# A change to a kernel

A Trainium2 kernel in Tile for eight cores. Each change is traced through the code before it is run; then its result is given, and at the end why.

## The inputs

From the reference program:

~~~python
D_MODEL = 2048
BATCH = 1
SEQ = 256
DEPTH = 2
CHUNK = 64
MIX_A = D_MODEL
MIX_B = D_MODEL
MIX = MIX_A + MIX_B
H_A = 8
DV_A = MIX_A // H_A
DK_A = DV_A // 2
QK_A = H_A * DK_A
H_B = 8
DB = MIX_B // H_B
CONV_W = 4
LRU_C = 8.0
EPS = 1e-6
SEG_SIZES = [2 * QK_A, MIX_A, MIX_A, MIX_A, H_A, H_A, MIX_B, MIX_B]
SPLIT_AT = [int(s) for s in np.cumsum(SEG_SIZES)[:-1]]
N_IN = int(sum(SEG_SIZES))
kernel_name = "hymba_style_mlstm_rglru_trunk"
_drawn_inputs = setup_float32
def setup_float32(seed: int = 0) -> dict:
    key = jax.random.key(0)
    ks = jax.random.split(key, 20)
    f32 = jnp.float32
    n = lambda k, shp: jax.random.normal(k, shp, f32)
    u_lam = jax.random.uniform(ks[13], (DEPTH, MIX_B), f32, 0.9, 0.999)
    s_lam = u_lam ** (1.0 / LRU_C)
    return {
        "x": n(ks[0], (BATCH, SEQ, D_MODEL)),
        "norm_g": 1.0 + 0.02 * n(ks[1], (DEPTH, D_MODEL)),
        "w_in": n(ks[2], (DEPTH, D_MODEL, N_IN)) * (D_MODEL ** -0.5),
        "i_bias": 0.1 * n(ks[3], (DEPTH, H_A)),
        "f_bias": jnp.linspace(3.0, 6.0, H_A, dtype=f32)[None, :] + 0.1 * n(ks[4], (DEPTH, H_A)),
        "qk_conv": n(ks[5], (DEPTH, CONV_W, 2 * QK_A)) * (CONV_W ** -0.5),
        "head_norm_g": 1.0 + 0.02 * n(ks[6], (DEPTH, MIX_A)),
        "lru_conv_w": n(ks[7], (DEPTH, CONV_W, MIX_B)) * (CONV_W ** -0.5),
        "lru_conv_b": 0.02 * n(ks[8], (DEPTH, MIX_B)),
        "w_a": n(ks[9], (DEPTH, H_B, DB, DB)) * (DB ** -0.5),
        "b_a": 0.02 * n(ks[10], (DEPTH, MIX_B)),
        "w_x": n(ks[11], (DEPTH, H_B, DB, DB)) * (DB ** -0.5),
        "b_x": 0.02 * n(ks[12], (DEPTH, MIX_B)),
        "lam": jnp.log(s_lam) - jnp.log1p(-s_lam),
        "w_out": n(ks[14], (DEPTH, MIX, D_MODEL)) * (MIX ** -0.5),
        "final_g": 1.0 + 0.02 * n(ks[15], (D_MODEL,)),
    }
def setup_float32(seed=0):
    import zlib
    import numpy as np
    out = dict(_drawn_inputs(seed))
    spreads = {}
    factors = {'i_bias': 27.637, 'head_norm_g': 4.782, 'b_a': 64.0, 'b_x': 39.946, 'final_g': 7.561}
    for name, (base, spread) in spreads.items():
        noise = np.random.default_rng([zlib.crc32(name.encode()), seed]).standard_normal(out[name].shape)
        drawn = base * np.exp(spread * noise) if base else spread * noise
        out[name] = __import__('jax').numpy.asarray(drawn.astype(out[name].dtype))
    for name, factor in factors.items():
        out[name] = (out[name] * factor).astype(out[name].dtype)
    return out
def setup_inputs():
    return {k: jnp.asarray(v).astype(jnp.bfloat16) for k, v in setup_float32(0).items()}
~~~

## The kernel

This version passes the check below.

~~~python
from concourse import mybir
import concourse.bass as bass
AF = mybir.ActivationFunctionType
ALU = mybir.AluOpType
F32 = mybir.dt.float32
BF = mybir.dt.bfloat16
AX = mybir.AxisListType
ET = mybir.EngineType
MESH = ("core_a", "core_b", "hbm")
EPS = 1e-6
QKSCALE = (128.0 ** -0.5) * 0.25
def input_shard_spec():
    return {
        "w_out": (None, None, MESH),
        "i_bias": (None, MESH),
        "f_bias": (None, MESH),
        "head_norm_g": (None, MESH),
        "lru_conv_w": (None, None, MESH),
        "lru_conv_b": (None, MESH),
        "w_a": (None, MESH, None, None),
        "b_a": (None, MESH),
        "w_x": (None, MESH, None, None),
        "b_x": (None, MESH),
        "lam": (None, MESH),
        "final_g": (MESH,),
    }
def kernel(tc, ins, outs):
    nc = tc.nc
    out = outs[0]
    w_in, w_out = ins["w_in"], ins["w_out"]
    x = ins["x"][0]
    V, A, G, T, S = nc.vector, nc.scalar, nc.gpsimd, nc.tensor, nc.sync
    from contextlib import ExitStack
    with ExitStack() as st:
        cp = st.enter_context(tc.sbuf_pool(name="cp", bufs=1))
        ps = st.enter_context(tc.psum_pool(name="ps", bufs=1))
        def tile(shape, dt, name):
            return cp.tile(shape, dt, name=name)
        def pproj(shape, dt=F32):
            return ps.tile(shape, dt, name="proj", tag="proj", bufs=4)
        def pmix(shape, dt=F32):
            return ps.tile(shape, dt, name="mix", tag="mix", bufs=4)
        st.enter_context(tc.manual_schedule(engines={ET.PE, ET.Activation, ET.SP, ET.DVE, ET.Pool}))
        def t4k():
            return cp.tile([128, 2048], BF, name="t4k", tag="t4k", bufs=3)
        xt = [t4k(), t4k()]
        for i in range(2):
            S.dma_start(out=xt[0][:, i * 1024:(i + 1) * 1024], in_=x[0:128, i * 1024:(i + 1) * 1024])
        prow = tile([128, 128], BF, "prow")
        grow = tile([16, 128], BF, "grow")
        A.dma_start(out=grow[:], in_=ins["norm_g"][0].rearrange("(j p) -> j p", p=128))
        A.dma_start(out=prow[0:16, :], in_=ins["lru_conv_w"].rearrange("l k (s p) -> (l k s) p", p=128))
        ident = tile([128, 128], F32, "ident")
        G.memset(ident[:], 0.0)
        G.affine_select(out=ident[:], in_=ident[:], compare_op=ALU.not_equal, fill=1.0,
                        base=0, pattern=[[-1, 128]], channel_multiplier=1)
        identb = tile([128, 128], BF, "identb")
        V.tensor_copy(identb[:], ident[:])
        pid = nc.sync.partition_id()
        pid_v = nc.vector.partition_id()
        rx, send = {}, {}
        for tb in range(2):
            for h in "ba":
                rx[h, 0, tb] = rx[h, 1, tb] = tile([128, 8, 2, 128], BF, f"rx{h}{tb}")
                for l in range(2):
                    send[h, l, tb] = tile([128, 2, 128], BF, f"tx{h}{l}{tb}")
            rx["x", 0, tb] = rx["x", 1, tb] = tile([128, 8, 258], BF, f"rxx{tb}")
            for l in range(2):
                send["x", l, tb] = tile([128, 258], BF, f"txx{l}{tb}")
        keys = list(rx)
        cc = st.enter_context(tc.collective(
            replica_groups=[list(range(8))],
            shared_outs=[rx[h, 0, tb][:] for h in "bax" for tb in range(2)], sems=len(keys)))
        sem = dict(zip(keys, cc.sems))
        def gather(h, l, tb):
            k = (h, l, tb)
            src, dst = send[k][:], rx[k][:]
            if len(src.shape) == 3:
                src = src.rearrange("p a b -> p (a b)")
                dst = dst.rearrange("p r a b -> p r (a b)")
            src, dst = src.bitcast(mybir.dt.int32), dst.bitcast(mybir.dt.int32)
            inc = cc.remote_dma_broadcast_einops(dst, src, remote_sem=sem[k], repeat="R p f -> S p R f")
            cc.wait_inc(sem[k], inc, acquire=[rx[k][:]])
        wdma = []
        hold = []
        def sync_dep(d, on):
            tc.add_manual_dep(d.ins, on.ins.name, mybir.DependencyInfo(
                mybir.DependencyClass.Sync, mybir.DependencyReason.DATA), reason="pace")
        def load(dst, src):
            d = S.dma_start(out=dst, in_=src)
            if len(wdma) >= 3:
                sync_dep(d, wdma[-3])
            for h in hold:
                sync_dep(d, h)
            hold.clear()
            wdma.append(d)
        C_XB, C_CB, C_BA, C_BX, C_LAM, C_HG, C_QK, C_G1 = 0, 16, 20, 24, 28, 32, 36, 52
        NP = 54
        for i, nm in enumerate(["lru_conv_b", "b_a", "b_x", "lam", "head_norm_g"]):
            (A if i < 2 else G).dma_start(out=prow[16 + 4 * i:20 + 4 * i, :], in_=ins[nm].rearrange("l (s p) -> (l s) p", p=128))
        ifb = tile([128, 2, 2], BF, "ifb")
        G.dma_start(out=ifb[:, :, 0], in_=ins["i_bias"].rearrange("l o -> (l o)").partition_broadcast(128))
        G.dma_start(out=ifb[:, :, 1], in_=ins["f_bias"].rearrange("l o -> (l o)").partition_broadcast(128))
        xs_tok = tile([128, 2, 256], BF, "xs_tok")
        fg = tile([128, 256], BF, "fg")
        W = {}
        def wload(dst, src, parts=2):
            n = dst.shape[1] // parts
            for i in range(parts):
                load(dst[:, i * n:(i + 1) * n], src[:, i * n:(i + 1) * n])
        def win_src(l, off, n):
            return w_in[l, :, bass.ds(pid * n + off, n)].rearrange("(j p) c -> p j c", p=128)
        def wslot(shape):
            return cp.tile(shape, BF, name="wbig", tag="wbig", bufs=10)
        for l in range(2):
            W["g", l] = tile([128, 16, 16], BF, f"wg{l}")
            W["xb", l] = wslot([128, 16, 256])
            W["vg", l] = wslot([128, 16, 258])
            W["qk", l] = wslot([128, 16, 2, 128])
            for nm in ["o", "zb", "za", "ob", "oa"]:
                W[nm, l] = wslot([128, 16, 256])
            W["a", l] = tile([128, 2, 256], BF, f"wa{l}")
            W["x", l] = tile([128, 2, 256], BF, f"wx{l}")
        def load_group(nm, l):
            if nm in ("ob", "oa"):
                wo_src = w_out[l].rearrange("(j p) c -> p j c", p=128)
                wload(W[nm, l], wo_src[:, 16:32] if nm == "ob" else wo_src[:, 0:16])
            elif nm == "ax":
                load(W["a", l][:], ins["w_a"][l, 0].rearrange("(k p) c -> p k c", p=128))
                load(W["x", l][:], ins["w_x"][l, 0].rearrange("(k p) c -> p k c", p=128))
            elif nm == "g":
                load(W["g", l][:], w_in[l, :, 8192:8208].rearrange("(j p) c -> p j c", p=128))
            elif nm == "vg":
                wload(W["vg", l][:, :, 0:256], win_src(l, 2048, 256))
            elif nm in "qk":
                i = "qk".index(nm)
                wload(W["qk", l][:, :, i, :], win_src(l, 1024 * i, 128))
            else:
                wload(W[nm, l], win_src(l, {"xb": 8208, "o": 4096, "zb": 10256, "za": 6144}[nm], 256))
        S.dma_start(out=xt[1][:], in_=x[128:256, :])
        S.dma_start(out=prow[36:52, :], in_=ins["qk_conv"].rearrange("l k (two c) -> (l k two) c", two=2)[:, bass.ds(pid * 128, 128)])
        S.dma_start(out=prow[52:54, :], in_=ins["norm_g"][1, bass.ds(pid * 256, 256)].rearrange("(j p) -> j p", p=128))
        for nm in ("xb", "g", "vg", "ax", "q", "k", "o", "zb", "za", "ob", "oa"):
            load_group(nm, 0)
        load_group("xb", 1)
        ones = tile([128, 128], F32, "ones")
        V.memset(ones[:], 1.0)
        epsc = tile([128, 1], F32, "epsc")
        V.memset(epsc[:], EPS)
        nones = tile([128, 1], F32, "nones")
        V.memset(nones[:], -1.0)
        onecol = tile([128, 1], BF, "onecol")
        V.memset(onecol[:], 1.0)
        mhalf = tile([128, 2], F32, "mhalf")
        V.memset(mhalf[:], -0.5)
        vext, xpad = [], []
        for l in range(2):
            ve = tile([128, 2, 257], BF, f"vext{l}")
            V.memset(ve[:, :, 256:257], 1.0)
            vext.append(ve)
            d = {}
            for nm in ("qk", "xb"):
                t = tile([128, 2, 260], BF, f"pad{nm}{l}")
                V.memset(t[:, :, 0:4], 0.0)
                d[nm] = t
            xpad.append(d)
        U = tile([128, 128], F32, "U")
        G.memset(U[:], 1.0)
        G.affine_select(out=U[:], in_=U[:], compare_op=ALU.is_ge, fill=0.0,
                        base=0, pattern=[[1, 128]], channel_multiplier=-1)
        mask = tile([128, 128], F32, "mask")
        G.memset(mask[:], 0.0)
        G.affine_select(out=mask[:], in_=mask[:], compare_op=ALU.is_ge, fill=1e30,
                        base=0, pattern=[[1, 128]], channel_multiplier=-1)
        zeros = tile([128, 128], F32, "zeros")
        V.memset(zeros[:], 0.0)
        A.preload_act_table_set("natural_log_exp_and_others")
        pw = pmix([128, 128])
        for i in range(18):
            T.matmul(pw[:], identb[:], identb[:], start=True, stop=True)
        gcol = tile([128, 16], F32, "gcol")
        pg = pmix([128, 16], BF)
        T.transpose(pg[:], grow[:], identb[0:16, 0:16])
        V.tensor_copy(gcol[:], pg[:])
        uT0 = [tile([128, 16, 128], BF, f"uT0{tb}") for tb in range(2)]
        ssq = tile([128, 2], F32, "ssq0")
        def square_x(tb):
            junk = t4k()
            A.activation(junk[:], xt[tb][:], AF.Square, accum_out=ssq[:, tb:tb + 1])
        def load_x(tb, qs=range(4)):
            for q in qs:
                pt = pproj([128, 4, 128], BF)
                for jj in range(4):
                    j = q * 4 + jj
                    T.transpose(pt[:, jj, :], xt[tb][:, j * 128:(j + 1) * 128], identb[:])
                V.tensor_tensor(uT0[tb][:, q * 4:q * 4 + 4, :], pt[:],
                                gcol[:, q * 4:q * 4 + 4].unsqueeze(2).to_broadcast([128, 4, 128]), op=ALU.mult)
        square_x(0)
        load_x(0)
        P = tile([128, NP], F32, "P")
        sp = tile([128, 4], F32, "sp")
        t4 = tile([128, 4], F32, "t4")
        sp4 = tile([128, 4], F32, "sp4")
        hb = tile([128, 8], F32, "hb")
        hg = tile([128, 4], F32, "hg")
        ifbf = tile([128, 2, 2], F32, "ifbf")
        def col(c):
            return P[:, c:c + 1]
        def params():
            pp = pmix([128, NP], BF)
            T.transpose(pp[:], prow[0:NP, :], identb[0:NP, 0:NP])
            V.tensor_copy(P[:], pp[:])
            lam = P[:, C_LAM:C_LAM + 4]
            V.scalar_tensor_tensor(t4[:], lam, -1.0, lam, op0=ALU.mult, op1=ALU.min)
            V.tensor_scalar(sp[:], lam, -1.0, 0.0, op0=ALU.mult, op1=ALU.max)
            V.tensor_scalar(hb[:], P[:, C_BA:C_BA + 8], 0.5, None, op0=ALU.mult)
            V.tensor_scalar(hg[:], P[:, C_HG:C_HG + 4], 0.5, None, op0=ALU.mult)
            A.activation(t4[:], t4[:], AF.Exp)
            A.activation(t4[:], t4[:], AF.Ln, bias=1.0)
        def params_post():
            V.tensor_add(sp[:], sp[:], t4[:])
            V.tensor_scalar(sp4[:], sp[:], 4.0, None, op0=ALU.mult)
        dcv = [{}, {}]
        def conv_diag(l, nm, on_act=False):
            c0 = C_QK if nm == "qk" else C_XB
            t = tile([128, 8, 128], BF, f"dcv{nm}{l}")
            for i in range(8):
                if on_act:
                    A.activation(t[:, i, :], identb[:], AF.Copy, scale=col(c0 + 8 * l + i))
                else:
                    V.tensor_scalar(t[:, i, :], identb[:], col(c0 + 8 * l + i), None, op0=ALU.mult)
            dcv[l][nm] = t
        x1T = tile([128, 2, 256], F32, "x1T")
        def tl(shape, dt, name, bufs=2):
            return cp.tile(shape, dt, name=name, tag=name, bufs=bufs)
        class Block:
            def __init__(self, l, tb, uT, prev=None):
                self.l, self.tb, self.uT, self.prev = l, tb, uT, prev
                self.c0, self.c1 = tb * 128, (tb + 1) * 128
                self.wd = 128 * (tb + 1)
            def cproj(self, wt):
                p = pproj([128, 2, 128])
                for s in range(2):
                    for j in range(16):
                        w = wt[:, j, s, :] if len(wt.shape) == 4 else wt[:, j, s * 128:(s + 1) * 128]
                        T.matmul(p[:, s, :], w, self.uT(j), start=j == 0, stop=j == 15)
                return p
            def tproj(self, wt, n):
                p = pproj([128, n])
                for j in range(16):
                    T.matmul(p[:], self.uT(j), wt[:, j, :], start=j == 0, stop=j == 15)
                return p
            def conv(self, nm):
                pad = xpad[self.l][nm]
                pc = pmix([128, 2, 128])
                for s in range(2):
                    for k in range(4):
                        T.matmul(pc[:, s, :], dcv[self.l][nm][:, 2 * k + s, :],
                                 pad[:, s, self.c0 + 1 + k:self.c0 + 129 + k], start=k == 0, stop=k == 3)
                return pc
            def rms(self, ssum):
                ms = tl([128, 1], F32, "ms")
                V.tensor_scalar(ms[:], ssum, 1.0 / 2048.0, EPS, op0=ALU.mult, op1=ALU.add)
                self.rc = tl([128, 1], F32, "rc")
                G.tensor_tensor(self.rc[:], ms[:], mhalf[:, 0:1], op=ALU.pow)
            def rms_post(self):
                self.hr = tl([128, 1], F32, "hr")
                V.tensor_scalar(self.hr[:], self.rc[:], 0.5, None, op0=ALU.mult)
                self.dg = tl([128, 128], F32, "dg")
                V.tensor_scalar(self.dg[:], ident[:], self.rc[:], None, op0=ALU.mult)
            def rbc(self):
                prb = pmix([128, 128])
                T.matmul(prb[:], ones[:], self.dg[:], start=True, stop=True)
                rb = tl([128, 128], F32, "rb")
                A.activation(rb[:], prb[:], AF.Copy)
                self.rb2 = rb[:].unsqueeze(1).to_broadcast([128, 2, 128])
            def proj(self, nm):
                self.pp = self.cproj(W[nm, self.l])
            def pad(self, nm):
                V.tensor_tensor(xpad[self.l][nm][:, :, 4 + self.c0:4 + self.c1], self.pp[:], self.rb2, op=ALU.mult)
            def convb(self):
                pc = self.conv("xb")
                self.xc = tl([128, 2, 128], BF, "xc")
                for s in range(2):
                    A.activation(self.xc[:, s, :], pc[:, s, :], AF.Identity, bias=col(C_CB + 2 * self.l + s))
            def gates(self):
                l, xc = self.l, self.xc
                tr = tl([128, 2, 128], F32, "tr")
                ti = tl([128, 2, 128], F32, "ti")
                for wt, t, b0 in ((W["a", l], tr, 0), (W["x", l], ti, 4)):
                    pg = pmix([128, 2, 128])
                    for s in range(2):
                        for k in range(2):
                            T.matmul(pg[:, s, :], wt[:, k, s * 128:(s + 1) * 128], xc[:, k, :], start=k == 0, stop=k == 1)
                    for s in range(2):
                        A.activation(t[:, s, :], pg[:, s, :], AF.Tanh, scale=0.5, bias=hb[:, b0 + 2 * l + s:b0 + 2 * l + s + 1])
                self.tr, self.ti = tr, ti
            def gates_b(self):
                aa = self.aa = tl([128, 2, 128], F32, "aa")
                tq = self.tq = tl([128, 2, 128], F32, "tq")
                tr = self.tr
                for s in range(2):
                    V.tensor_scalar(tr[:, s, :], tr[:, s, :], 1.0, sp4[:, 2 * self.l + s:2 * self.l + s + 1], op0=ALU.add, op1=ALU.mult)
                A.activation(aa[:], tr[:], AF.Exp, scale=-1.0)
                A.activation(tq[:], tr[:], AF.Tanh)
            def gates_post(self):
                ti, aa, tq, xc = self.ti, self.aa, self.tq, self.xc
                a2 = self.a2 = tl([128, 2, 128], F32, "a2")
                V.tensor_mul(a2[:], aa[:], aa[:])
                V.scalar_tensor_tensor(a2[:], a2[:], 1.0, tq[:], op0=ALU.add, op1=ALU.mult)
                V.tensor_scalar(a2[:], a2[:], 1e-37, None, op0=ALU.max)
                V.scalar_tensor_tensor(ti[:], ti[:], 1.0, xc[:], op0=ALU.add, op1=ALU.mult)
            def lru(self):
                a2 = self.a2
                A.activation(a2[:], a2[:], AF.Ln)
                A.activation(a2[:], a2[:], AF.Exp, scale=0.5)
            def scan(self):
                a2, ti, aa = self.a2, self.ti, self.aa
                V.scalar_tensor_tensor(ti[:], ti[:], 0.25, a2[:], op0=ALU.mult, op1=ALU.mult)
                self.hB = tl([128, 2, 128], F32, "hB")
                for s in range(2):
                    init = 0.0 if self.tb == 0 else self.prev.hB[:, s, 127:128]
                    V.tensor_tensor_scan(self.hB[:, s, :], aa[:, s, :], ti[:, s, :], init, op0=ALU.mult, op1=ALU.add)
            def gatecols(self):
                l = self.l
                for h in range(2):
                    V.tensor_copy(W["vg", l][:, :, 256 + h:257 + h], W["g", l][:, :, bass.ds(pid_v + 8 * h, 1)])
            def vg(self, g2, lo=0, hi=16):
                l = self.l
                if lo == 0:
                    self.pv = pproj([128, 258])
                pv = self.pv
                for j in range(lo, hi):
                    T.matmul(pv[:], self.uT(j), W["vg", l][:, j, :], start=j == 0, stop=j == 15)
                if hi == 16:
                    V.scalar_tensor_tensor(g2[:, :, self.tb], pv[:, 256:258], self.rc[:], ifbf[:, l, :], op0=ALU.mult, op1=ALU.add)
                    A.activation(vext[l][:, self.tb, 0:256], pv[:, 0:256], AF.Copy, scale=self.rc[:])
            def rmat(self, g2, lf):
                tb = self.tb
                self.ig = g2[:, 0, tb:tb + 1]
                ul = self.ul = tl([128, 128], F32, "ul")
                self.R = tl([128, 128], F32, "R")
                V.tensor_scalar(ul[:], U[:, 0:128], lf[:, tb:tb + 1], None, op0=ALU.mult)
                V.scalar_tensor_tensor(self.R[:], ident[:], self.ig, ul[:], op0=ALU.mult, op1=ALU.subtract)
                if tb == 0:
                    self.nlf = tl([128, 128], F32, "nlf")
                    V.tensor_scalar(self.nlf[:], ones[:], lf[:, 0:1], -1.0, op0=ALU.mult, op1=ALU.mult)
            def decay(self):
                tb, prev = self.tb, self.prev
                pa = self.pa = pmix([128, 130])
                if tb == 1:
                    T.matmul(pa[:, 0:128], ones[:], prev.nlf[:], start=True, stop=False)
                T.matmul(pa[:, 0:128], ones[:], self.R[:], start=tb == 0, stop=True)
                if tb == 1:
                    T.matmul(pa[:, 128:129], prev.nlf[:], ones[:, 0:1], start=True, stop=False)
                T.matmul(pa[:, 128:129], self.R[:], ones[:, 0:1], start=tb == 0, stop=True)
            def decay_post(self):
                tb, prev, wd, pa = self.tb, self.prev, self.wd, self.pa
                mbc = self.mbc = tl([128, 128], F32, "mbc")
                init = 0.0 if tb == 0 else prev.mbc[:, 127:128]
                V.tensor_tensor_scan(mbc[:], zeros[:, 0:128], pa[:, 0:128], init, op0=ALU.max, op1=ALU.max)
                acol = self.acol = tl([128, 1], F32, "acol")
                V.tensor_copy(acol[:], pa[:, 128:129])
                E = tl([128, 256], F32, "E")
                if tb == 1:
                    V.tensor_scalar(E[:, 128:256], mbc[:], prev.acol[:], 0.0, op0=ALU.subtract, op1=ALU.max)
                V.scalar_tensor_tensor(E[:, 0:128], mbc[:], acol[:], mask[:], op0=ALU.subtract, op1=ALU.max)
                self.PT = tl([128, 256], F32, "PT")
                A.activation(self.PT[:, 0:wd], E[:, 0:wd], AF.Exp, scale=-1.0)
            def floor(self):
                pm = pmix([128, 1])
                if self.tb == 1:
                    T.matmul(pm[:], self.prev.nlf[:], ones[:, 0:1], start=True, stop=False)
                T.matmul(pm[:], self.ul[:], nones[:], start=self.tb == 0, stop=False)
                T.matmul(pm[:], self.mbc[0:1, :], nones[0:1, :], start=False, stop=True)
                em = self.em = tl([128, 1], F32, "em")
                V.tensor_scalar(em[:], pm[:], 2.0, 87.0, op0=ALU.mult, op1=ALU.min)
                A.activation(em[:], em[:], AF.Exp)
            def convqk(self):
                pc = self.conv("qk")
                self.pc = pc
                th = self.th = tl([128, 2, 128], F32, "thqk")
                A.activation(th[:], pc[:], AF.Tanh, scale=0.5)
            def qk_post(self):
                pc, th = self.pc, self.th
                self.qk = tl([128, 2, 128], BF, "qkT")
                V.scalar_tensor_tensor(self.qk[:], th[:], 1.0, pc[:], op0=ALU.add, op1=ALU.mult)
            def score(self):
                wd = self.wd
                pS = pmix([128, 256])
                T.matmul(pS[:, 0:128], self.qk[:, 1, :], self.qk[:, 0, :], start=True, stop=True)
                if self.tb == 1:
                    T.matmul(pS[:, 128:256], self.prev.qk[:, 1, :], self.qk[:, 0, :], start=True, stop=True)
                self.pS = pS
            def score_post(self):
                wd, pS = self.wd, self.pS
                self.sc = tl([128, 256], BF, "sc")
                V.scalar_tensor_tensor(self.sc[:, 0:wd], pS[:, 0:wd], QKSCALE, self.PT[:, 0:wd], op0=ALU.mult, op1=ALU.mult)
            def ogate(self):
                po = self.tproj(W["o", self.l], 256)
                self.to = tl([128, 256], F32, "to")
                A.activation(self.to[:], po[:], AF.Tanh, scale=self.hr[:])
            def numer(self):
                l, tb = self.l, self.tb
                pn = pmix([128, 257])
                if tb == 1:
                    T.matmul(pn[:], self.sc[:, 128:256], vext[l][:, 0, :], start=True, stop=False)
                T.matmul(pn[:], self.sc[:, 0:128], vext[l][:, tb, :], start=tb == 0, stop=True)
                self.pn = pn
            def numer_post(self):
                pn = self.pn
                hh = self.hh = tl([128, 256], F32, "hh")
                V.scalar_tensor_tensor(hh[:], self.to[:], 1.0, pn[:, 0:256], op0=ALU.add, op1=ALU.mult)
                d2 = tl([128, 1], F32, "d2")
                V.tensor_scalar(d2[:], pn[:, 256:257], pn[:, 256:257], self.em[:], op0=ALU.mult, op1=ALU.max)
                bs = tl([128, 6], F32, "bs")
                V.bn_stats(bs[:], hh[:])
                mv = self.mv = tl([128, 2], F32, "mv")
                V.bn_aggr(mv[:], bs[:])
                V.scalar_tensor_tensor(d2[:], d2[:], 4.0 * EPS, mv[:, 1:2], op0=ALU.mult, op1=ALU.add)
                rs = self.rs = tl([128, 1], F32, "rs")
                G.tensor_tensor(rs[:], d2[:], mhalf[:, 0:1], op=ALU.pow)
            def hnorm(self):
                self.hn = tl([128, 256], BF, "hn")
                V.tensor_scalar(self.hn[:], self.hh[:], self.mv[:, 0:1], self.rs[:], op0=ALU.subtract, op1=ALU.mult)
            def headT(self):
                l = self.l
                hnT = pmix([128, 2, 128], BF)
                for s in range(2):
                    T.transpose(hnT[:, s, :], self.hn[:, s * 128:(s + 1) * 128], identb[:])
                self.hnS = tl([128, 2, 128], BF, "hnS")
                for s in range(2):
                    A.activation(self.hnS[:, s, :], hnT[:, s, :], AF.Copy, scale=hg[:, 2 * l + s:2 * l + s + 1])
            def zgate(self, h):
                zz = self.zz = tl([128, 2, 128], BF, "zz" + h)
                V.tensor_tensor(zz[:], self.pp[:], self.rb2, op=ALU.mult)
                tz = self.tz = tl([128, 2, 128], BF, "tz" + h)
                A.activation(tz[:], zz[:], AF.Tanh, scale=0.5)
            def branch(self, h):
                val = self.hB if h == "b" else self.hnS
                zz, tz = self.zz, self.tz
                V.tensor_mul(zz[:], zz[:], val[:])
                d = V.scalar_tensor_tensor(send[h, self.l, self.tb][:], tz[:], 1.0, zz[:], op0=ALU.add, op1=ALU.mult)
                gather(h, self.l, self.tb)
                return d
        def logf(g2):
            af = tl([128, 2], F32, "af")
            f = g2[:, 1, :]
            V.scalar_tensor_tensor(af[:], f, -1.0, f, op0=ALU.mult, op1=ALU.min)
            A.preload_act_table_set("natural_log_exp_and_others")
            A.activation(af[:], af[:], AF.Exp)
            A.activation(af[:], af[:], AF.Ln, bias=1.0)
            return af
        def logf_post(g2, af, b0, b1):
            lf = tl([128, 2], F32, "lf")
            V.scalar_tensor_tensor(lf[:], g2[:, 1, :], 0.0, af[:], op0=ALU.min, op1=ALU.subtract)
            b0.rmat(g2, lf)
            b1.rmat(g2, lf)
        def ksrc(l, tb):
            return [(W["o" + h, l], 2 * R + s, rx[h, l, tb][:, R, s, :]) for h in "ba" for R in range(8) for s in range(2)]
        def out0_res(tb):
            po = [pproj([128, 128]) for s in range(2)]
            for s in range(2):
                T.matmul(po[s][:], xs_tok[:, tb, s * 128:(s + 1) * 128], identb[:], start=True, stop=False)
            return po
        def out0_mm(po, tb, lo, hi):
            ks = ksrc(0, tb)
            for s in range(2):
                for i in range(lo, hi):
                    w, j, y = ks[i]
                    T.matmul(po[s][:], w[:, j, s * 128:(s + 1) * 128], y, start=False, stop=i == 31)
        def out0_post(po, tb):
            c0, c1 = tb * 128, (tb + 1) * 128
            sq = tile([128, 2, 128], BF, f"sq{tb}")
            sd = send["x", 0, tb]
            for s in range(2):
                V.tensor_scalar(sd[:, s * 128:(s + 1) * 128], po[s][:], col(C_G1 + s), None, op0=ALU.mult)
                A.activation(sq[:, s, :], po[s][:], AF.Square)
            for s in range(2):
                A.activation(x1T[:, s, c0:c1], po[s][:], AF.Copy)
            return sq
        def out0_send(sq, tb):
            sd = send["x", 0, tb]
            pss = pmix([128, 1])
            for s in range(2):
                T.matmul(pss[:], sq[:, s, :], onecol[:], start=s == 0, stop=s == 1)
            d = V.tensor_copy(sd[:, 256:258].bitcast(F32), pss[:])
            gather("x", 0, tb)
            return d
        def sumsq(l, tb):
            t = tile([128, 1], F32, f"ss{l}{tb}")
            V.tensor_reduce(t[:], rx["x", 0, tb][:, :, 256:258].bitcast(F32).rearrange("p r b -> p b r"), axis=AX.X, op=ALU.add)
            return t
        def fin_res(tb):
            pf = pproj([128, 256])
            for s in range(2):
                T.matmul(pf[:, s * 128:(s + 1) * 128], x1T[:, s, tb * 128:(tb + 1) * 128], ident[:], start=s == 0, stop=False)
            return pf
        def fin_mm(pf, tb, lo, hi):
            ks = ksrc(1, tb)
            for i in range(lo, hi):
                w, j, y = ks[i]
                T.matmul(pf[:], y, w[:, j, :], start=False, stop=i == 31)
        def fin_post(pf, tb):
            sd = send["x", 1, tb]
            sj = tile([128, 256], BF, f"sj{tb}")
            A.activation(sj[:], pf[:], AF.Square, accum_out=sd[:, 256:258].bitcast(F32))
            V.tensor_mul(sd[:, 0:256], pf[:], fg[:])
            gather("x", 1, tb)
        def fin_norm(tb):
            t = sumsq(1, tb)
            rf = tile([128, 1], F32, f"rf{tb}")
            A.activation(rf[:], t[:], AF.Ln, scale=1.0 / 2048.0, bias=epsc[:])
            A.activation(rf[:], rf[:], AF.Exp, scale=-0.5)
            return rf
        def fin_store(tb, rf):
            of = t4k()
            for i in range(2):
                V.tensor_scalar(of[:, i * 1024:(i + 1) * 1024].rearrange("p (r c) -> p r c", r=4),
                                rx["x", 1, tb][:, 4 * i:4 * i + 4, 0:256], rf[:], None, op0=ALU.mult)
                S.dma_start(out=out[0, tb * 128:(tb + 1) * 128, i * 1024:(i + 1) * 1024], in_=of[:, i * 1024:(i + 1) * 1024])
        def back(b0, b1, g2, after):
            af = logf(g2)
            b0.lru()
            b1.lru()
            A.preload_act_table_set("exp_and_others")
            b0.proj("qk")
            b0.pad("qk")
            logf_post(g2, af, b0, b1)
            b1.proj("qk")
            b1.pad("qk")
            b0.convqk()
            b0.decay()
            b0.qk_post()
            b0.decay_post()
            b0.ogate()
            b1.convqk()
            b1.decay()
            b1.qk_post()
            b1.decay_post()
            b0.floor()
            b0.score()
            b0.score_post()
            b1.ogate()
            b1.floor()
            b1.score()
            b0.numer()
            b0.numer_post()
            b1.score_post()
            b0.hnorm()
            b0.proj("zb")
            b0.scan()
            b1.numer()
            b0.zgate("b")
            b0.headT()
            b1.numer_post()
            after("b", 0, b0.branch("b"))
            b1.hnorm()
            b0.proj("za")
            b0.zgate("a")
            b1.scan()
            after("a", 0, b0.branch("a"))
            b1.proj("zb")
            b1.zgate("b")
            b1.headT()
            after("b", 1, b1.branch("b"))
            b1.proj("za")
            b1.zgate("a")
            after("a", 1, b1.branch("a"))
        A0 = Block(0, 0, lambda j: uT0[0][:, j, :])
        A1 = Block(0, 1, lambda j: uT0[1][:, j, :], A0)
        g20 = tile([128, 2, 2], F32, "g20")
        square_x(1)
        params()
        A0.rms(ssq[:, 0:1])
        load_x(1, range(0, 2))
        A0.rms_post()
        load_x(1, range(2, 4))
        A1.rms(ssq[:, 1:2])
        params_post()
        V.tensor_copy(ifbf[:], ifb[:])
        for tb in range(2):
            V.tensor_copy(xs_tok[:, tb, :], xt[tb][:, bass.ds(pid_v * 256, 256)])
        A1.rms_post()
        A0.proj("xb")
        A0.rbc()
        conv_diag(0, "xb", True)
        A0.pad("xb")
        A1.proj("xb")
        A1.rbc()
        A1.pad("xb")
        A0.gatecols()
        A0.convb()
        A0.vg(g20, 0, 8)
        A1.convb()
        A0.gates()
        A0.gates_b()
        A0.vg(g20, 8, 16)
        A1.gates()
        A0.gates_post()
        A1.gates_b()
        A1.vg(g20)
        conv_diag(0, "qk")
        A1.gates_post()
        def after0(h, tb, d):
            hold.append(d)
            if (h, tb) == ("a", 0):
                load_group("ax", 1)
                load_group("g", 1)
            if (h, tb) == ("a", 1):
                load_group("vg", 1)
        back(A0, A1, g20, after0)
        po0 = out0_res(0)
        out0_mm(po0, 0, 0, 32)
        sq0 = out0_post(po0, 0)
        po1 = out0_res(1)
        out0_mm(po1, 1, 0, 8)
        hold.append(out0_send(sq0, 0))
        load_group("q", 1)
        conv_diag(1, "xb")
        out0_mm(po1, 1, 8, 32)
        sq1 = out0_post(po1, 1)
        hold.append(out0_send(sq1, 1))
        S.dma_start(out=fg[:], in_=ins["final_g"][:].partition_broadcast(128))
        for nm in ("k", "o", "zb", "za", "ob", "oa"):
            load_group(nm, 1)
        conv_diag(1, "qk")
        def u1(tb):
            return lambda j: rx["x", 0, tb][:, j // 2, (j % 2) * 128:(j % 2 + 1) * 128]
        B0 = Block(1, 0, u1(0))
        B1 = Block(1, 1, u1(1), B0)
        g21 = tile([128, 2, 2], F32, "g21")
        B0.gatecols()
        B0.rms(sumsq(0, 0)[:])
        B0.rms_post()
        B0.proj("xb")
        B0.rbc()
        B0.pad("xb")
        B0.vg(g21)
        B1.rms(sumsq(0, 1)[:])
        B1.rms_post()
        B1.proj("xb")
        B1.rbc()
        B1.pad("xb")
        B0.convb()
        B1.vg(g21, 0, 8)
        B0.gates()
        B0.gates_b()
        B1.convb()
        B0.gates_post()
        B1.vg(g21, 8, 16)
        B1.gates()
        B1.gates_b()
        B1.gates_post()
        back(B0, B1, g21, lambda h, tb, d: None)
        A.preload_act_table_set("natural_log_exp_and_others")
        pf0 = fin_res(0)
        fin_mm(pf0, 0, 0, 32)
        fin_post(pf0, 0)
        pf1 = fin_res(1)
        fin_mm(pf1, 1, 0, 32)
        fin_post(pf1, 1)
        fin_store(0, fin_norm(0))
        fin_store(1, fin_norm(1))
~~~

## The check

Each version is built for the chip and then run in the instruction-level simulator with its race detector on. The run must end, and the outputs must be finite and agree with the reference within bounds. A version can fail by a data race, a semaphore race, a deadlock, NaN or inf, wrong values, a read of memory that it has not written, or a refusal by the build. The simulator fills memory that was never written with NaN and refuses most reads of bytes that still belong to an earlier tile. Tile gives a tile its slot at its first write; tiles of one tag take their slots in the order in which the code first writes them, while other ready work may be reordered; a deadlock over slots is found when the kernel is built.

## Change 1, to the kernel above

~~~diff
--- before.py
+++ after.py
@@ -67,20 +67,22 @@
             rx["x", 0, tb] = rx["x", 1, tb] = tile([128, 8, 258], BF, f"rxx{tb}")
             for l in range(2):
                 send["x", l, tb] = tile([128, 258], BF, f"txx{l}{tb}")
-        keys = list(rx)
+        keys = [k for k in rx if k != ("x", 1, 1)] + [("xl", 1, 1), ("xh", 1, 1)]
         cc = st.enter_context(tc.collective(
             replica_groups=[list(range(8))],
             shared_outs=[rx[h, 0, tb][:] for h in "bax" for tb in range(2)], sems=len(keys)))
         sem = dict(zip(keys, cc.sems))
         def gather(h, l, tb):
-            k = (h, l, tb)
-            src, dst = send[k][:], rx[k][:]
-            if len(src.shape) == 3:
+            lo, hi = {"xl": (0, 128), "xh": (128, 258)}.get(h, (0, 258))
+            src, dst = send[h[0], l, tb][:], rx[h[0], l, tb][:]
+            if h[0] == "x":
+                src, dst = src[:, lo:hi], dst[:, :, lo:hi]
+            else:
                 src = src.rearrange("p a b -> p (a b)")
                 dst = dst.rearrange("p r a b -> p r (a b)")
-            src, dst = src.bitcast(mybir.dt.int32), dst.bitcast(mybir.dt.int32)
-            inc = cc.remote_dma_broadcast_einops(dst, src, remote_sem=sem[k], repeat="R p f -> S p R f")
-            cc.wait_inc(sem[k], inc, acquire=[rx[k][:]])
+            i32 = mybir.dt.int32
+            inc = cc.remote_dma_broadcast_einops(dst.bitcast(i32), src.bitcast(i32), remote_sem=sem[h, l, tb], repeat="R p f -> S p R f")
+            cc.wait_inc(sem[h, l, tb], inc, acquire=[dst])
         wdma = []
         hold = []
         def sync_dep(d, on):
@@ -142,7 +144,8 @@
         S.dma_start(out=prow[52:54, :], in_=ins["norm_g"][1, bass.ds(pid * 256, 256)].rearrange("(j p) -> j p", p=128))
         for nm in ("xb", "g", "vg", "ax", "q", "k", "o", "zb", "za", "ob", "oa"):
             load_group(nm, 0)
-        load_group("xb", 1)
+        for nm in ("xb", "ax", "g"):
+            load_group(nm, 1)
         ones = tile([128, 128], F32, "ones")
         V.memset(ones[:], 1.0)
         epsc = tile([128, 1], F32, "epsc")
@@ -230,7 +233,8 @@
                 else:
                     V.tensor_scalar(t[:, i, :], identb[:], col(c0 + 8 * l + i), None, op0=ALU.mult)
             dcv[l][nm] = t
-        x1T = tile([128, 2, 256], F32, "x1T")
+        x1h = tile([128, 2, 256], BF, "x1h")
+        x1l = tile([128, 2, 256], BF, "x1l")
         def tl(shape, dt, name, bufs=2):
             return cp.tile(shape, dt, name=name, tag=name, bufs=bufs)
         class Block:
@@ -238,13 +242,14 @@
                 self.l, self.tb, self.uT, self.prev = l, tb, uT, prev
                 self.c0, self.c1 = tb * 128, (tb + 1) * 128
                 self.wd = 128 * (tb + 1)
-            def cproj(self, wt):
-                p = pproj([128, 2, 128])
-                for s in range(2):
+            def proj(self, nm, ss=range(2)):
+                wt = W[nm, self.l]
+                if 0 in ss:
+                    self.pp = pproj([128, 2, 128])
+                for s in ss:
                     for j in range(16):
                         w = wt[:, j, s, :] if len(wt.shape) == 4 else wt[:, j, s * 128:(s + 1) * 128]
-                        T.matmul(p[:, s, :], w, self.uT(j), start=j == 0, stop=j == 15)
-                return p
+                        T.matmul(self.pp[:, s, :], w, self.uT(j), start=j == 0, stop=j == 15)
             def tproj(self, wt, n):
                 p = pproj([128, n])
                 for j in range(16):
@@ -274,15 +279,19 @@
                 rb = tl([128, 128], F32, "rb")
                 A.activation(rb[:], prb[:], AF.Copy)
                 self.rb2 = rb[:].unsqueeze(1).to_broadcast([128, 2, 128])
-            def proj(self, nm):
-                self.pp = self.cproj(W[nm, self.l])
             def pad(self, nm):
                 V.tensor_tensor(xpad[self.l][nm][:, :, 4 + self.c0:4 + self.c1], self.pp[:], self.rb2, op=ALU.mult)
-            def convb(self):
-                pc = self.conv("xb")
-                self.xc = tl([128, 2, 128], BF, "xc")
-                for s in range(2):
-                    A.activation(self.xc[:, s, :], pc[:, s, :], AF.Identity, bias=col(C_CB + 2 * self.l + s))
+            def convb(self, s):
+                l, c0, pad = self.l, self.c0, xpad[self.l]["xb"]
+                if s == 0:
+                    self.xc = tl([128, 2, 128], BF, "xc")
+                    self.xa = tl([128, 2, 128], F32, "xa")
+                xa = self.xa
+                w = [col(C_XB + 8 * l + 2 * k + s) for k in range(4)]
+                src = [pad[:, s, c0 + 1 + k:c0 + 129 + k] for k in range(4)]
+                G.tensor_scalar(xa[:, s, :], src[0], w[0], col(C_CB + 2 * l + s), op0=ALU.mult, op1=ALU.add)
+                for k in range(1, 4):
+                    G.scalar_tensor_tensor(self.xc[:, s, :] if k == 3 else xa[:, s, :], src[k], w[k], xa[:, s, :], op0=ALU.mult, op1=ALU.add)
             def gates(self):
                 l, xc = self.l, self.xc
                 tr = tl([128, 2, 128], F32, "tr")
@@ -338,40 +347,41 @@
             def rmat(self, g2, lf):
                 tb = self.tb
                 self.ig = g2[:, 0, tb:tb + 1]
+                self.lf = lf
                 ul = self.ul = tl([128, 128], F32, "ul")
                 self.R = tl([128, 128], F32, "R")
                 V.tensor_scalar(ul[:], U[:, 0:128], lf[:, tb:tb + 1], None, op0=ALU.mult)
                 V.scalar_tensor_tensor(self.R[:], ident[:], self.ig, ul[:], op0=ALU.mult, op1=ALU.subtract)
-                if tb == 0:
-                    self.nlf = tl([128, 128], F32, "nlf")
-                    V.tensor_scalar(self.nlf[:], ones[:], lf[:, 0:1], -1.0, op0=ALU.mult, op1=ALU.mult)
             def decay(self):
-                tb, prev = self.tb, self.prev
                 pa = self.pa = pmix([128, 130])
-                if tb == 1:
-                    T.matmul(pa[:, 0:128], ones[:], prev.nlf[:], start=True, stop=False)
-                T.matmul(pa[:, 0:128], ones[:], self.R[:], start=tb == 0, stop=True)
-                if tb == 1:
-                    T.matmul(pa[:, 128:129], prev.nlf[:], ones[:, 0:1], start=True, stop=False)
-                T.matmul(pa[:, 128:129], self.R[:], ones[:, 0:1], start=tb == 0, stop=True)
+                T.matmul(pa[:, 0:128], ones[:], self.R[:], start=True, stop=True)
+                T.matmul(pa[:, 128:129], self.R[:], ones[:, 0:1], start=True, stop=True)
+                if self.tb == 1:
+                    T.matmul(pa[:, 129:130], ones[:], self.lf[:, 0:1], start=True, stop=True)
             def decay_post(self):
                 tb, prev, wd, pa = self.tb, self.prev, self.wd, self.pa
+                cols = self.cols = tl([128, 2], F32, "cols")
+                V.tensor_copy(cols[:, 0:wd // 128], pa[:, 128:128 + wd // 128])
                 mbc = self.mbc = tl([128, 128], F32, "mbc")
-                init = 0.0 if tb == 0 else prev.mbc[:, 127:128]
-                V.tensor_tensor_scan(mbc[:], zeros[:, 0:128], pa[:, 0:128], init, op0=ALU.max, op1=ALU.max)
-                acol = self.acol = tl([128, 1], F32, "acol")
-                V.tensor_copy(acol[:], pa[:, 128:129])
+                init = 0.0
+                if tb == 1:
+                    sh = tl([128, 2], F32, "sh")
+                    V.tensor_scalar(sh[:, 0:1], prev.mbc[:, 127:128], cols[:, 1:2], None, op0=ALU.add)
+                    V.tensor_scalar(sh[:, 1:2], prev.cols[:, 0:1], cols[:, 1:2], None, op0=ALU.add)
+                    init = sh[:, 0:1]
+                    V.tensor_scalar(mbc[:], zeros[:], init, None, op0=ALU.add)
+                    V.tensor_tensor_scan(mbc[:], mbc[:], pa[:, 0:128], init, op0=ALU.max, op1=ALU.max)
+                else:
+                    V.tensor_tensor_scan(mbc[:], zeros[:], pa[:, 0:128], init, op0=ALU.max, op1=ALU.max)
                 E = tl([128, 256], F32, "E")
                 if tb == 1:
-                    V.tensor_scalar(E[:, 128:256], mbc[:], prev.acol[:], 0.0, op0=ALU.subtract, op1=ALU.max)
-                V.scalar_tensor_tensor(E[:, 0:128], mbc[:], acol[:], mask[:], op0=ALU.subtract, op1=ALU.max)
+                    V.tensor_scalar(E[:, 128:256], mbc[:], sh[:, 1:2], 0.0, op0=ALU.subtract, op1=ALU.max)
+                V.scalar_tensor_tensor(E[:, 0:128], mbc[:], cols[:, 0:1], mask[:], op0=ALU.subtract, op1=ALU.max)
                 self.PT = tl([128, 256], F32, "PT")
                 A.activation(self.PT[:, 0:wd], E[:, 0:wd], AF.Exp, scale=-1.0)
             def floor(self):
                 pm = pmix([128, 1])
-                if self.tb == 1:
-                    T.matmul(pm[:], self.prev.nlf[:], ones[:, 0:1], start=True, stop=False)
-                T.matmul(pm[:], self.ul[:], nones[:], start=self.tb == 0, stop=False)
+                T.matmul(pm[:], self.ul[:], nones[:], start=True, stop=False)
                 T.matmul(pm[:], self.mbc[0:1, :], nones[0:1, :], start=False, stop=True)
                 em = self.em = tl([128, 1], F32, "em")
                 V.tensor_scalar(em[:], pm[:], 2.0, 87.0, op0=ALU.mult, op1=ALU.min)
@@ -477,8 +487,12 @@
                 V.tensor_scalar(sd[:, s * 128:(s + 1) * 128], po[s][:], col(C_G1 + s), None, op0=ALU.mult)
                 A.activation(sq[:, s, :], po[s][:], AF.Square)
             for s in range(2):
-                A.activation(x1T[:, s, c0:c1], po[s][:], AF.Copy)
+                A.activation(x1h[:, s, c0:c1], po[s][:], AF.Copy)
             return sq
+        def x1_low(po, tb):
+            c0, c1 = tb * 128, (tb + 1) * 128
+            for s in range(2):
+                V.tensor_sub(x1l[:, s, c0:c1], po[s][:], x1h[:, s, c0:c1])
         def out0_send(sq, tb):
             sd = send["x", 0, tb]
             pss = pmix([128, 1])
@@ -491,22 +505,23 @@
             t = tile([128, 1], F32, f"ss{l}{tb}")
             V.tensor_reduce(t[:], rx["x", 0, tb][:, :, 256:258].bitcast(F32).rearrange("p r b -> p b r"), axis=AX.X, op=ALU.add)
             return t
-        def fin_res(tb):
-            pf = pproj([128, 256])
-            for s in range(2):
-                T.matmul(pf[:, s * 128:(s + 1) * 128], x1T[:, s, tb * 128:(tb + 1) * 128], ident[:], start=s == 0, stop=False)
+        def fin_mm(tb, c0, n):
+            pf = pproj([128, n])
+            first = True
+            for s in range(c0 // 128, (c0 + n) // 128):
+                for part in (x1h, x1l):
+                    o = s * 128 - c0
+                    T.matmul(pf[:, o:o + 128], part[:, s, tb * 128:(tb + 1) * 128], identb[:], start=first, stop=False)
+                    first = False
+            ks = ksrc(1, tb)
+            for i, (w, j, y) in enumerate(ks):
+                T.matmul(pf[:], y, w[:, j, c0:c0 + n], start=False, stop=i == 31)
             return pf
-        def fin_mm(pf, tb, lo, hi):
-            ks = ksrc(1, tb)
-            for i in range(lo, hi):
-                w, j, y = ks[i]
-                T.matmul(pf[:], y, w[:, j, :], start=False, stop=i == 31)
-        def fin_post(pf, tb):
+        def fin_post(pf, tb, c0, n, acc):
             sd = send["x", 1, tb]
-            sj = tile([128, 256], BF, f"sj{tb}")
-            A.activation(sj[:], pf[:], AF.Square, accum_out=sd[:, 256:258].bitcast(F32))
-            V.tensor_mul(sd[:, 0:256], pf[:], fg[:])
-            gather("x", 1, tb)
+            sj = tl([128, n], BF, f"sj{n}")
+            A.activation(sj[:], pf[:], AF.Square, accum_out=acc)
+            V.tensor_mul(sd[:, c0:c0 + n], pf[:], fg[:, c0:c0 + n])
         def fin_norm(tb):
             t = sumsq(1, tb)
             rf = tile([128, 1], F32, f"rf{tb}")
@@ -522,31 +537,36 @@
         def back(b0, b1, g2, after):
             af = logf(g2)
             b0.lru()
-            b1.lru()
             A.preload_act_table_set("exp_and_others")
             b0.proj("qk")
             b0.pad("qk")
             logf_post(g2, af, b0, b1)
+            b1.gates()
+            b1.gates_b()
             b1.proj("qk")
             b1.pad("qk")
             b0.convqk()
+            b1.gates_post()
+            b0.ogate()
+            b0.qk_post()
             b0.decay()
-            b0.qk_post()
             b0.decay_post()
-            b0.ogate()
             b1.convqk()
+            b1.qk_post()
             b1.decay()
-            b1.qk_post()
-            b1.decay_post()
-            b0.floor()
             b0.score()
             b0.score_post()
+            b1.decay_post()
             b1.ogate()
-            b1.floor()
+            b0.floor()
             b1.score()
             b0.numer()
             b0.numer_post()
+            b1.floor()
             b1.score_post()
+            A.preload_act_table_set("natural_log_exp_and_others")
+            b1.lru()
+            A.preload_act_table_set("exp_and_others")
             b0.hnorm()
             b0.proj("zb")
             b0.scan()
@@ -584,31 +604,29 @@
         A1.rms_post()
         A0.proj("xb")
         A0.rbc()
-        conv_diag(0, "xb", True)
         A0.pad("xb")
+        for s in range(2):
+            A0.convb(s)
         A1.proj("xb")
         A1.rbc()
         A1.pad("xb")
+        for s in range(2):
+            A1.convb(s)
+        conv_diag(0, "qk")
         A0.gatecols()
-        A0.convb()
-        A0.vg(g20, 0, 8)
-        A1.convb()
+        A0.vg(g20)
         A0.gates()
         A0.gates_b()
-        A0.vg(g20, 8, 16)
-        A1.gates()
+        A1.vg(g20)
         A0.gates_post()
-        A1.gates_b()
-        A1.vg(g20)
-        conv_diag(0, "qk")
-        A1.gates_post()
         def after0(h, tb, d):
             hold.append(d)
             if (h, tb) == ("a", 0):
-                load_group("ax", 1)
-                load_group("g", 1)
+                load(*halves(W["vg", 1][:, :, 0:256], win_src(1, 2048, 256), 0))
             if (h, tb) == ("a", 1):
-                load_group("vg", 1)
+                load(*halves(W["vg", 1][:, :, 0:256], win_src(1, 2048, 256), 1))
+        def halves(dst, src, i):
+            return dst[:, 8 * i:8 * i + 8], src[:, 8 * i:8 * i + 8]
         back(A0, A1, g20, after0)
         po0 = out0_res(0)
         out0_mm(po0, 0, 0, 32)
@@ -616,49 +634,55 @@
         po1 = out0_res(1)
         out0_mm(po1, 1, 0, 8)
         hold.append(out0_send(sq0, 0))
+        x1_low(po0, 0)
         load_group("q", 1)
-        conv_diag(1, "xb")
+        conv_diag(1, "qk")
         out0_mm(po1, 1, 8, 32)
         sq1 = out0_post(po1, 1)
-        hold.append(out0_send(sq1, 1))
-        S.dma_start(out=fg[:], in_=ins["final_g"][:].partition_broadcast(128))
-        for nm in ("k", "o", "zb", "za", "ob", "oa"):
-            load_group(nm, 1)
-        conv_diag(1, "qk")
         def u1(tb):
             return lambda j: rx["x", 0, tb][:, j // 2, (j % 2) * 128:(j % 2 + 1) * 128]
         B0 = Block(1, 0, u1(0))
         B1 = Block(1, 1, u1(1), B0)
         g21 = tile([128, 2, 2], F32, "g21")
+        B0.proj("xb", [0])
+        hold.append(out0_send(sq1, 1))
+        x1_low(po1, 1)
+        S.dma_start(out=fg[:], in_=ins["final_g"][:].partition_broadcast(128))
+        for nm in ("k", "o", "zb", "za", "ob", "oa"):
+            load_group(nm, 1)
         B0.gatecols()
         B0.rms(sumsq(0, 0)[:])
         B0.rms_post()
-        B0.proj("xb")
+        B0.proj("xb", [1])
+        B0.vg(g21, 0, 8)
         B0.rbc()
         B0.pad("xb")
-        B0.vg(g21)
+        B0.convb(0)
+        B0.vg(g21, 8, 16)
         B1.rms(sumsq(0, 1)[:])
+        B0.convb(1)
         B1.rms_post()
         B1.proj("xb")
         B1.rbc()
         B1.pad("xb")
-        B0.convb()
-        B1.vg(g21, 0, 8)
+        for s in range(2):
+            B1.convb(s)
+        B1.vg(g21)
         B0.gates()
         B0.gates_b()
-        B1.convb()
         B0.gates_post()
-        B1.vg(g21, 8, 16)
-        B1.gates()
-        B1.gates_b()
-        B1.gates_post()
         back(B0, B1, g21, lambda h, tb, d: None)
         A.preload_act_table_set("natural_log_exp_and_others")
-        pf0 = fin_res(0)
-        fin_mm(pf0, 0, 0, 32)
-        fin_post(pf0, 0)
-        pf1 = fin_res(1)
-        fin_mm(pf1, 1, 0, 32)
-        fin_post(pf1, 1)
-        fin_store(0, fin_norm(0))
+        sd = send["x", 1, 0]
+        fin_post(fin_mm(0, 0, 256), 0, 0, 256, sd[:, 256:258].bitcast(F32))
+        gather("x", 1, 0)
+        soa = tile([128, 2], F32, "soa")
+        fin_post(fin_mm(1, 0, 128), 1, 0, 128, soa[:, 0:1])
+        gather("xl", 1, 1)
+        rf0 = fin_norm(0)
+        pfb = fin_mm(1, 128, 128)
+        fin_store(0, rf0)
+        fin_post(pfb, 1, 128, 128, soa[:, 1:2])
+        V.tensor_add(send["x", 1, 1][:, 256:258].bitcast(F32), soa[:, 0:1], soa[:, 1:2])
+        gather("xh", 1, 1)
         fin_store(1, fin_norm(1))
~~~

### Trace

1. Hunks in order.
- `keys`/`gather`: `("x",1,1)` becomes `xl` (columns 0:128) and `xh` (128:258); 13 semaphores instead of 12; `acquire=[dst]`.
- `ax` and `g` of layer 1 are loaded earlier into their own tiles.
- `x1T` becomes `x1h` and `x1l` (bf16).
- `proj` can run one half of its PSUM tile.
- `convb` moves from TensorE to GpSimd, with a new tag `xa`.
- `decay`, `decay_post` and `floor` work relative to the block; `nlf` and `acol` go, `lf`, `cols` and `sh` come.
- `x1_low`, `fin_mm` and `fin_post` are new or split; `sj` tags change.
- `back` is reordered, with `b1.gates` and `gates_post` moved inside and `b1.lru` moved later in it.
- The driver is reordered; the `vg` load is split by `halves`; the tail is split, with `soa`.

2. Gather keys. `rx` holds 3 names × 2 × 2 = 12 keys; one is dropped and two are added, giving 13. Calls use `("x",0,0)`, `("x",0,1)`, `("x",1,0)`, `("xl",1,1)`, `("xh",1,1)` and the a/b keys, each once, so every semaphore has one gather. `h[0]` maps `xl` to `x`. Slice 0:128 is 64 int32 words; 128:258 starts at byte 256 and is 65 words; the row pitch of 516 bytes is 129 words, so the bitcast divides evenly.

3. Can `xl` land on a peer still reading layer-0 data in `rxx1`? `xl` follows `fin_mm(1, 0, 128)`, whose `ksrc(1, 1)` reads all a/b gathers of every core. Each core's `a,1,1` send comes from `tz`, which comes from `b1.proj("za")`, TensorE's last read of `u1(1)`. The PSUM skill page says matmuls complete in program order. `sumsq(0, 1)` feeds `rc`, hence the same send. Closed by that chain. After `xl` leaves, `fin_post` writes columns 128:256 and the add writes 256:258, disjoint from the bytes being sent. `fin_store(1)` reads the union of both acquired parts, and `sumsq(1,1)` reads 256:258 from `xh`.

4. Weights. First writes to `wbig`: eight of layer 0, then `xb1` ninth and `vg1` tenth; the eleventh, `qk1`, reuses a slot of layer 0. That order is unchanged. `halves` is defined before `back` calls `after0`. Halves 0:8 and 8:16 together cover 16 rows, both before `B0.vg`; `gatecols` fills columns 256:258 after `g1`. The early `ax` and `g` loads carry no hold and have private tiles.

5. `convb`. The old diagonal index was `2*k+s` with `col(C_XB+8l+2k+s)`; the new `w[k]` is the same column. At tb=1, k=0 reads columns 129:257 and k=3 reads 132:260, the old windows. Halo columns 0:4 are zeroed. `P` is written by `params()` earlier. Step k=3 writes `xc` from `xa`; all operands are in SBUF, as GpSimd requires. Do successive GpSimd instructions cross cores? Each partition reads only itself, so no other core's write is involved. The multiply and add are elementwise forms with [128,1] scalars. The Trainium skill does not say that this fused form is barred there; the printed lines give no refusal.

6. `decay` by number. Let F0 be the sum of `lf[:,0]`. The old block-1 columns were ig − F0 − F'; the new ones are ig − F', greater by F0. `pa[:,129:130]` is onesᵀ·lf[:,0] = F0 on every partition. `sh[:,0]` is the previous maximum plus F0, `sh[:,1]` the previous columns plus F0. Filling `mbc` with `init` makes the first max harmless, and the old floor of 0 shifts to F0, which is no greater than `sh[:,0]` because the previous maximum is at least 0. Both subtractions in `E` are unchanged. `floor` gives −F' − (m+F0) = −F − m, as before.

7. PSUM bits in `pa`: three single-matmul groups, each `start=True, stop=True`, so clearing the bank's bits harms no unfinished sum. Columns 128:130 are read only as far as written: `wd // 128` is 1 for tb=0 and 2 for tb=1. `cols[:,1]` of tb=0 is never read. The scan's output equals its first input at the same indices, with one PSUM input, so an element is read before its replacement.

8. Final accumulation. For n=256: s=0 high starts, s=0 low adds, s=1 high finds cleared bits and overwrites, s=1 low adds, then 32 matmuls add. For n=128 one s remains and o=0. High plus low reproduces x1 closely. `x1_low` reads `po` after `x1h` is written, and both tiles are filled for both tb before the tail.

9. Slots of `proj`, four banks. `po0` and `po1` hold four. `B0.proj("xb",[0])` needs a bank of `po0`, released after `x1_low(po0, 0)`. That VectorE work sits after `out0_send(sq0, 0)`, whose matmul sits earlier on TensorE than B0's projection, so no cycle forms. `B0.vg` takes the other `po0` bank. `B1.proj` needs a `po1` bank, freed by `x1_low(po1, 1)`, which follows only `out0_send(sq1, 1)`. That TensorE pair now follows `B0.proj("xb",[0])`, which waits on `x,0,0` only, already sent by every core. Half 1's `start` clears bits after half 0 has finished accumulating.

10. Order in `back`. `b1.gates` takes two `mix` banks, read by ScalarE before later ones. Then `b0.pc`, `b0.pa`, `b1.pc`, `b1.pa`, `b0.pS`: each reader (`b0.qk_post`, `b0.decay_post`, `b1.qk_post`) precedes any VectorE work that needs the bank's next owner. The fourth live, `b0.floor`, comes after `score_post` and `b1.decay_post` in VectorE order. `b1.lru` runs after `gates_post` and before `b1.scan`. `b1.gates` uses Tanh with `exp_and_others` active, which the skill's table page lists for that set.

11. Two-slot tags: `xc`, `xa`, `tr`, `a2` and `cols` alternate A0, A1, B0, B1. B0 writes its `xc` after A0's last read in `gates_post`; `a2` of A1 is written before B0's. `lf` has one tile per layer. On GpSimd, `B0.convb(0)` waits for `B0.pad`, which needs `rb`, not `B1.rms`; no loop.

12. Space: removed xb diagonals free 4096 bytes and `nlf` 1024; `xa` adds 2048, `sj` 512, and `x1h`+`x1l` equal `x1T`. The total falls. `soa` columns are each written by an accumulator output before the add.

13. No fault follows. The riskiest access is the early remote write of `xl` into `rxx1`, closed by the `a,1,1` gathers in `ksrc(1, 1)`; the remaining doubt is GpSimd's acceptance of the fused operations. The forecast is a pass.

Verdict before the run: it passes the check (chance of passing: 77 in 100).

### Result

The version was refused by the build.

~~~text
ValueError: I-395: Engine Pool is invalid for TensorScalarPtr instruction. Must be DVE. A scalar_tensor_tensor runs only on the Vector engine (DVE), and the compiler refuses the program. Use nc.vector.scalar_tensor_tensor
~~~

## Trying a fix

The build refuses a TensorScalarPtr instruction on engine Pool and names scalar_tensor_tensor as an operation that only the Vector engine runs. In `convb` the change issues `G.scalar_tensor_tensor(...)` for k = 1, 2, 3: three calls for each s, on every block of both layers. No other printed line issues this form through `G`; the others go through `V`. Step 5 weighed this very form and let it pass. The repair must supply the four-tap sum and its bias without it. Moving the taps to `V` would satisfy the message, but the change placed the convolution on GpSimd. `G.tensor_tensor` already runs there in `rms` and `numer_post`, so a multiply by a broadcast column followed by an add keeps the placement. The first tap's `G.tensor_scalar` also carries two pointer scalars and likely risks the same refusal, so it is mended alike.

~~~diff
--- before.py
+++ after.py
@@ -288,9 +288,12 @@
                     self.xa = tl([128, 2, 128], F32, "xa")
                 xa = self.xa
-                w = [col(C_XB + 8 * l + 2 * k + s) for k in range(4)]
+                w = [col(C_XB + 8 * l + 2 * k + s).to_broadcast([128, 128]) for k in range(4)]
                 src = [pad[:, s, c0 + 1 + k:c0 + 129 + k] for k in range(4)]
-                G.tensor_scalar(xa[:, s, :], src[0], w[0], col(C_CB + 2 * l + s), op0=ALU.mult, op1=ALU.add)
+                G.tensor_tensor(xa[:, s, :], src[0], w[0], op=ALU.mult)
+                G.tensor_tensor(xa[:, s, :], xa[:, s, :], col(C_CB + 2 * l + s).to_broadcast([128, 128]), op=ALU.add)
                 for k in range(1, 4):
-                    G.scalar_tensor_tensor(self.xc[:, s, :] if k == 3 else xa[:, s, :], src[k], w[k], xa[:, s, :], op0=ALU.mult, op1=ALU.add)
+                    xw = tl([128, 128], F32, "xw")
+                    G.tensor_tensor(xw[:], src[k], w[k], op=ALU.mult)
+                    G.tensor_tensor(self.xc[:, s, :] if k == 3 else xa[:, s, :], xa[:, s, :], xw[:], op=ALU.add)
             def gates(self):
                 l, xc = self.l, self.xc
~~~

Every convolution instruction becomes a two-input elementwise one on SBUF operands, the kind GpSimd already accepts here. Each still works on its own partition. The two `xw` slots add 1024 bytes per partition, less than the removed diagonals and `nlf` free beyond the new tiles. Their writer and reader are both GpSimd, and each `xw` is read by the add right after the multiply that writes it, so no slot cycle arises. Risks are the bf16-by-fp32 product with a zero-step column and a fault hidden behind the refusal. A pass is likelier than not. Chance of passing: 80 in 100.

The patched version passed the check.

The run confirms that without `G.scalar_tensor_tensor` the build accepts `convb`, and that the outputs stay within bounds; the patched version was not run on a chip. The patch cures the fault and keeps the convolution on GpSimd. It gives up the fused form: eight GpSimd instructions per call instead of four, and the tag `xw`. Replacing `G.tensor_scalar` was not tested alone, so its need is unproven. Issuing the fused taps through `V` is another place to mend.

## Why change 1 failed

The rule that decides the case comes from the build's message: the fused `scalar_tensor_tensor` is an instruction of the Vector engine alone. The engine and the instruction form settle the refusal, whatever the order, slots or values. Before the change every such call went through `V`, and the calls through `G` were `memset`, `affine_select`, DMA starts and `tensor_tensor` with `ALU.pow`.

On a chip. The build refuses this version, so no program exists and nothing reaches a chip.

The trace in hindsight. Step 5 went wrong where it closed the question of the fused form with "the printed lines give no refusal". The absence of a refusal was taken as legality, and "as GpSimd requires" tested only the memory of the operands, not whether the engine has the instruction. Before the run, the printed code showed that every existing `scalar_tensor_tensor` went through `V` and that the form was new on `G`. That made it a question to leave open, though only the message settles it.

Step 13's "No fault follows" fails for the same reason. It kept a doubt about "GpSimd's acceptance of the fused operations" but ranked the early write of `xl` above it as the riskiest access. The patched version leaves that write as it was and passes.

To carry over. When a change moves work to GpSimd, check each instruction form against that engine as well as its operands' memory: `scalar_tensor_tensor` is accepted on the Vector engine only.
